# A change to a kernel

A Trainium2 kernel in raw Bass. Each change is traced through the code before it is run; then its result is given, and at the end why.

## The inputs

From the reference program:

~~~python
D_MODEL = 1024
BATCH = 1
SEQ = 1024
DEPTH = 1
CHUNK = 64
Q_BLOCK = 2 * CHUNK
D_MIX = D_MODEL
ATTN_HEADS = 8
HEAD_DIM = 64
D_ATTN = ATTN_HEADS * HEAD_DIM
D_CONV = D_MIX - D_ATTN
CONV_WIDTH = 3
N_EXPERTS = 32
TOP_K = 4
D_EXPERT = D_MODEL
SWIGLU_LIMIT = 7.0
SWIGLU_ALPHA = 1.702
MOE_BLOCK = 128
N_MOD = 6
EPS = 1e-6
SPLITS = (D_ATTN, 2 * D_ATTN, 3 * D_ATTN, 3 * D_ATTN + ATTN_HEADS,
          3 * D_ATTN + ATTN_HEADS + D_CONV, 3 * D_ATTN + ATTN_HEADS + 2 * D_CONV)
D_IN_PROJ = 3 * D_ATTN + ATTN_HEADS + 3 * D_CONV
kernel_name = "hybrid_fox_shortconv_moe_adaln"
_drawn_inputs = setup_inputs
def setup_inputs(seed: int = 0) -> dict:
    key = jax.random.key(seed)
    ks = jax.random.split(key, 20)
    L, D = DEPTH, D_MODEL
    nrm = jax.random.normal
    return {
        "x": nrm(ks[0], (BATCH, SEQ, D), jnp.float32),
        "c": nrm(ks[1], (BATCH, D), jnp.float32),
        "w_ada": nrm(ks[2], (L, D, N_MOD * D), jnp.float32) * (0.5 * D ** -0.5),
        "b_ada": nrm(ks[3], (L, N_MOD * D), jnp.float32) * 0.01,
        "norm1_w": 1.0 + 0.1 * nrm(ks[4], (L, D), jnp.float32),
        "w_in": nrm(ks[5], (L, D, D_IN_PROJ), jnp.float32) * D ** -0.5,
        "b_forget": 3.0 + 0.5 * nrm(ks[6], (L, ATTN_HEADS), jnp.float32),
        "q_norm_w": 1.0 + 0.1 * nrm(ks[7], (L, HEAD_DIM), jnp.float32),
        "k_norm_w": 1.0 + 0.1 * nrm(ks[8], (L, HEAD_DIM), jnp.float32),
        "conv_w": nrm(ks[9], (L, CONV_WIDTH, D_CONV), jnp.float32) * CONV_WIDTH ** -0.5,
        "attn_out_norm_w": 1.0 + 0.1 * nrm(ks[10], (L, D_ATTN), jnp.float32),
        "conv_out_norm_w": 1.0 + 0.1 * nrm(ks[11], (L, D_CONV), jnp.float32),
        "w_out": nrm(ks[12], (L, D_MIX, D), jnp.float32) * D_MIX ** -0.5,
        "norm2_w": 1.0 + 0.1 * nrm(ks[13], (L, D), jnp.float32),
        "w_router": nrm(ks[14], (L, D, N_EXPERTS), jnp.float32) * D ** -0.5,
        "b_router": nrm(ks[15], (L, N_EXPERTS), jnp.float32) * 0.01,
        "w_gate_up": nrm(ks[16], (L, N_EXPERTS, D, 2 * D_EXPERT), jnp.float32) * D ** -0.5,
        "b_gate_up": nrm(ks[17], (L, N_EXPERTS, 2 * D_EXPERT), jnp.float32) * 0.01,
        "w_down": nrm(ks[18], (L, N_EXPERTS, D_EXPERT, D), jnp.float32) * D_EXPERT ** -0.5,
        "b_down": nrm(ks[19], (L, N_EXPERTS, D), jnp.float32) * 0.01,
    }
def setup_inputs(seed=0):
    import zlib
    import numpy as np
    out = dict(_drawn_inputs(seed))
    spreads = {}
    factors = {'b_ada': 3.027,
     'q_norm_w': 3.563,
     'k_norm_w': 3.945,
     'b_router': 6.101,
     'b_gate_up': 29.273,
     'b_down': 35.677}
    for name, (base, spread) in spreads.items():
        noise = np.random.default_rng([zlib.crc32(name.encode()), seed]).standard_normal(out[name].shape)
        drawn = base * np.exp(spread * noise) if base else spread * noise
        out[name] = __import__('jax').numpy.asarray(drawn.astype(out[name].dtype))
    for name, factor in factors.items():
        out[name] = (out[name] * factor).astype(out[name].dtype)
    return out
~~~

## The kernel

This version passes the check below. Parts that the changes do not touch are left out, as marked.

~~~python
import math
from contextlib import ExitStack
import concourse.bass as bass
from concourse import mybir
ALU = mybir.AluOpType
ACT = mybir.ActivationFunctionType
AX_X = mybir.AxisListType.X
F32 = mybir.dt.float32
F32R = mybir.dt.float32r
BF16 = mybir.dt.bfloat16
I32 = mybir.dt.int32
U32 = mybir.dt.uint32
P = 128
EPS = 1e-6
NEG = -(2.0 ** 100)
class Chain:
    def __init__(self, eng, sem, start=0):
        self.eng, self.sem, self.start, self.n = eng, sem, start, 0
    def link(self, ins):
        ins.then_inc(self.sem, 1)
        self.n += 1
        self.eng.wait_ge(self.sem, self.start + self.n)
class Shared:
# ... lines 24 to 30 left out
    def settle(self, eng):
        eng.sem_inc(self.idle, 1)
# ... lines 33 to 35 left out
def shared(nc, ctx, a):
    s = Shared()
    s.T, s.D = a["x"].shape[1], a["x"].shape[2]
    s.NT, s.KT = s.T // P, s.D // P
    s.H, s.HD = a["b_forget"].shape[1], a["q_norm_w"].shape[1]
    s.DA, s.DC = s.H * s.HD, a["conv_w"].shape[2]
    s.CT = s.DC // P
    s.E, s.TOPK = a["w_gate_up"].shape[1], 4
# ... lines 44 to 46 left out
    def sb(name, shape, dt, stack=ctx):
        return stack.enter_context(nc.sbuf_tensor(name, shape, dt))
    s.sb = sb
# ... lines 50 to 58 left out
    s.list_d = dram("list_d", [s.E * s.T, 3], I32)
# ... lines 60 to 69 left out
    s.psum = ctx.enter_context(nc.psum_tensor("psum", [P, 8, 512], F32))
    return s
def project_block(nc, s, a):
    T, D, NT, KT, CT, H, HD, HALF = s.T, s.D, s.NT, s.KT, s.CT, s.H, s.HD, s.HALF
    SW = 256
    PIECE = 2
    NP = KT // PIECE
    psum = s.psum
# ... lines 78 to 82 left out
    for base, kind in ((0, "q"), (DA, "k")):
# ... lines 84 to 90 left out
    for j, (kind, col, w, t0) in enumerate(slabs):
# ... lines 92 to 103 left out
    with ExitStack() as ctx:
        def sb(name, shape, dt, stack=ctx):
            return stack.enter_context(nc.sbuf_tensor(name, shape, dt))
# ... lines 107 to 163 left out
        def store_q(eng, k):
            j, kind, _, h, tile = units[qk_units[k]]
# ... lines 166 to 175 left out
        def conv_square(eng, y):
            eng.wait_ge(csq_ok, y + 1)
            nc.tensor.matmul(psum[:, 6 + y % 2, :], chanmean[:, :], sq[y % 2][:, :], start=(y < 2),
                             stop=(y >= 2 * CT - 2), skip_group_check=True).then_inc(cms_mm, 1)
        def mod_columns(eng, r):
            eng.wait_ge(modrow_ok, r + 1)
            for q in range(SW // P):
                mm = nc.tensor.matmul(psum[:, 4, r * (SW // P) + q:r * (SW // P) + q + 1],
                                      mod_row[r % 2][:, q * P:(q + 1) * P], s.ones_row[:, 0:1],
                                      start=True, stop=True)
            mm.then_inc(cols_mm, 1)
        with nc.Block() as block:
            @block.sync
            def _(sp):
# ... lines 190 to 205 left out
            def _(pool):
# ... lines 207 to 215 left out
                for c, base in ((1, T), (2, s.TOPK * T)):
                    own.link(nc.gpsimd.iota(nolist[:, :, c:c + 1].rearrange("p (a n) c -> p a (n c)", n=P),
                                            pattern=[[0, s.E * T // P // P], [1, P]], base=base,
                                            channel_multiplier=0))
# ... lines 220 to 223 left out
                col = lambda v, n: v.rearrange("a (k p) -> p (a k)", p=n)
# ... lines 225 to 232 left out
                pool.dma_start(s.list_d.rearrange("(p n) a -> p n a", p=P), nolist[:, :, :]).then_inc(nolist_st, 16)
                for k, n in enumerate(qk_units):
# ... lines 235 to 237 left out
                    nc.gpsimd.tensor_tensor(sq[k % 2][:, :], qraw[k % 2][:, :], qraw[k % 2][:, :],
                                            ALU.mult).then_inc(sq_ok, 1)
# ... lines 240 to 243 left out
                for m, n in enumerate(v_units):
                    j, _, _, i, t0 = units[n]
# ... lines 246 to 260 left out
                for k in range(2 * CT):
# ... lines 262 to 265 left out
                    nc.gpsimd.tensor_tensor(sq[k % 2][:, :], s.convn[:, ct, h * HALF:(h + 1) * HALF],
                                            s.convn[:, ct, h * HALF:(h + 1) * HALF], ALU.mult).then_inc(csq_ok, 1)
# ... lines 268 to 273 left out
            def _(act):
# ... lines 275 to 349 left out
                for h in range(2):
                    act.wait_ge(cms_mm, 2 * CT - 1 + h)
                    root(NQK + h, 6)
            @block.vector
            def _(dve):
# ... lines 355 to 358 left out
                nc.vector.tensor_tensor(s.csilu[:, :], cT[:, :], ce[:, 0:KT], ALU.mult).then_inc(csilu_ok, 1)
                def xn(i):
# ... lines 361 to 363 left out
                    nc.vector.tensor_scalar(xin[:, i, :], xin[:, i, :], rs[:, NT + i:NT + i + 1], None,
                                            ALU.mult).then_inc(xnorm, 1)
# ... lines 366 to 368 left out
                for r in range(NADA):
# ... lines 370 to 372 left out
                    nc.vector.tensor_tensor(mod_row[r % 2][:, :], psum[0:1, r % 4, 0:SW],
                                            brow[:, r * SW:(r + 1) * SW], ALU.add).then_inc(modrow_ok, 1)
# ... lines 375 to 378 left out
                nc.vector.scalar_tensor_tensor(gain1[:, :], psum[:, 4, KT:2 * KT], 1.0, n1w[:, :],
                                               ALU.add, ALU.mult).then_inc(mod_ok, 1)
# ... lines 381 to 388 left out
                def h_lo(n):
                    u, kt = n // KT, n % KT
# ... lines 391 to 394 left out
                for u in range(2):
                    for kt in range(KT):
# ... lines 397 to 400 left out
                        nc.vector.tensor_scalar(h32[n % 2][:, :], psum[:, 5 + n % 3, :], gain1[:, kt:kt + 1],
                                                shift1[:, kt:kt + 1], ALU.mult, ALU.add).then_inc(h32_ok, 1)
# ... lines 403 to 406 left out
                def norm_qk(k):
# ... lines 408 to 413 left out
                    nc.vector.scalar_tensor_tensor(stage[k % 2][:, :], qraw[k % 2][:, :], qkw[:, w:w + 1],
                                                   rstd[k % 2][:, :], ALU.mult, ALU.mult).then_inc(qn_ok, 1)
                k = m = 0
                for n, (j, kind, ct, h, tile) in enumerate(units):
# ... lines 418 to 430 left out
                    elif kind == "f":
# ... lines 432 to 434 left out
                        nc.vector.tensor_scalar(fz[:, :], src[0:H, :], bf[:, 0:1], None, ALU.add).then_inc(fz_ok, 1)
# ... lines 436 to 470 left out
                dve.wait_ge(csq_ok, 2 * CT)
# ... lines 472 to 479 left out
            def _(pe):
                pe.wait_ge(csilu_ok, 1)
                pe.wait_ge(consts, 1)
                for r in range(NADA):
# ... lines 484 to 486 left out
                    for k in range(KT):
                        mm = nc.tensor.matmul(psum[0:1, r % 4, 0:SW], s.csilu[:, k:k + 1], raw[r % 2][:, k, :],
                                              start=(k == 0), stop=(k == KT - 1))
                    mm.then_inc(ada_mm, 1)
# ... lines 491 to 493 left out
                def turn_x(n):
                    u, kt = n // KT, n % KT
                    if n >= 3:
                        pe.wait_ge(h32_ok, n - 2)
                    for t in range(4):
                        mm = nc.tensor.transpose(psum[:, 5 + n % 3, t * P:(t + 1) * P],
                                                 xin[:, 4 * u + t, kt * P:(kt + 1) * P], s.ident[:, :])
                    mm.then_inc(hT_mm, 1)
# ... lines 502 to 507 left out
                for n, (j, kind, ct, h, tile) in enumerate(units):
# ... lines 509 to 517 left out
                    steps = [(x_, w_, kt) for kt in range(KT) for x_, w_ in ((hhi, whi), (hhi, wlo), (hlo, whi))]
                    for q, (hx, wx, kt) in enumerate(steps):
                        st, sp_ = q == 0, q == len(steps) - 1
                        if kind == "v":
                            mm = nc.tensor.matmul(psum[:, n % 4, 0:SW], hx[:, kt, h * P:(h + 1) * P],
                                                  wx[j % 2][:, kt, :], start=st, stop=sp_)
                        else:
                            mm = nc.tensor.matmul(psum[:, n % 4, :], wx[j % 2][:, kt, ct * P:(ct + 1) * P],
                                                  hx[:, kt, h * HALF:(h + 1) * HALF], start=st, stop=sp_)
                    mm.then_inc(unit_mm, 1)
# ... lines 528 to 538 left out
                conv_square(pe, 2 * CT - 1)
def attention_block(nc, s, a):
    T, D, NT, KT, H, HD = s.T, s.D, s.NT, s.KT, s.H, s.HD
    psum = s.psum
    QB = 4
    NU = H * NT // QB
    chunks = [(u, kt) for u in range(NU) for kt in range(QB * (u % 2 + 1))]
    NCH = len(chunks)
    BLOCKS = H * NT
    R = 4
    PW = 2048
    NPIECE = 4 * D // PW * KT
    TB, OB = 4, 7
    def first(c):
        u, kt = chunks[c]
        return max(0, kt - QB * (u % 2))
# ... lines 555 to 565 left out
    def copied(c):
        u, kt = chunks[c]
        return u - 1 if kt == 1 and u else None
    def finished(c):
        u, kt = chunks[c]
        return u - 1 if kt == 3 and u else None
# ... lines 572 to 578 left out
    with ExitStack() as ctx:
        def sb(name, shape, dt):
            return ctx.enter_context(nc.sbuf_tensor(name, shape, dt))
# ... lines 582 to 609 left out
        with nc.Block() as block:
            @block.sync
            def _(sp):
# ... lines 613 to 635 left out
            def _(pool):
# ... lines 637 to 639 left out
                nc.gpsimd.affine_select(out=mask32[:, :], in_=mask32[:, :], compare_op=ALU.is_ge, fill=-NEG, base=0,
                                        pattern=[[-1, P]], channel_multiplier=1).then_inc(mask_ok, 1)
# ... lines 642 to 649 left out
                for r in range(NPIECE):
# ... lines 651 to 653 left out
                    own.link(nc.gpsimd.tensor_tensor(wp[r % 2][:, :], wp[r % 2][:, :],
                                                     s.csilu[:, k:k + 1].broadcast_to([P, PW]), ALU.mult))
                    own.link(nc.gpsimd.tensor_tensor(s.modacc[:, cols], s.modacc[:, cols], wp[r % 2][:, :], ALU.add))
# ... lines 657 to 659 left out
            def _(act):
# ... lines 661 to 691 left out
            def _(dve):
# ... lines 693 to 703 left out
                def finish(u):
# ... lines 705 to 710 left out
                    nc.vector.tensor_tensor(s.attn[:, i0:i0 + QB, h * HD:(h + 1) * HD],
                                            psum[:, bank, 0:QB * HD].rearrange("p (a n) -> p a n", n=HD),
                                            rl[:, n0:n0 + QB].rearrange("p (a n) -> p a n", n=1)
                                            .broadcast_to([P, QB, HD]), ALU.mult).then_inc(o_ok, 1)
# ... lines 715 to 727 left out
            def _(pe):
# ... lines 729 to 733 left out
                def scores(n):
# ... lines 735 to 742 left out
                    for c0 in range(0, L, 512):
# ... lines 744 to 748 left out
                        mm = nc.tensor.matmul(to, q2[g][:, rows], k2[g][:, c0:c0 + w], start=False, stop=not diag)
                        if diag:
                            mm = nc.tensor.matmul(to[:, w - P:w], s.ident_r[:, :], s.mask[:, :],
                                                  start=False, stop=True)
                    mm.then_inc(s_mm, 1)
                def turn(c):
                    u, kt = chunks[c]
# ... lines 756 to 759 left out
                    for j in range(j0, QB):
                        mm = nc.tensor.transpose(psum[:, TB + r % 3, (j - j0) * P:(j - j0 + 1) * P],
                                                 probs(NT * h + QB * (u % 2) + j)[:, kt * P:(kt + 1) * P], s.ident[:, :])
                    mm.then_inc(pt_mm, 1)
                def values(c):
                    u, kt = chunks[c]
                    h, at = u // 2, first(c) * P
                    g = h % 2
                    if kt == 0:
# ... lines 769 to 772 left out
                    last = kt == QB * (u % 2 + 1) - 1
                    pe.wait_ge(ptlo_ok, c + 1)
                    for part in (pthi, ptlo):
                        mm = nc.tensor.matmul(psum[:, OB, at:QB * P], vhl[g][:, kt, :], part[c % R][:, 0:QB * P - at],
                                              start=(kt == 0 and part is pthi), stop=(last and part is ptlo),
                                              skip_group_check=True)
                    mm.then_inc(pv_mm, 1)
                def fold_out(u):
# ... lines 781 to 783 left out
                    for j in range(QB):
                        mm = nc.tensor.matmul(psum[:, TB + r % 3, j * HD:(j + 1) * HD], outT[u % 2][:, j * P:(j + 1) * P],
                                              fold[:, :], start=True, stop=True)
                    mm.then_inc(fold_mm, 1)
# ... lines 788 to 801 left out
def mixer_block(nc, s, a):
    T, D, NT, KT, CT, E, K4 = s.T, s.D, s.NT, s.KT, s.CT, s.E, s.TOPK
    psum = s.psum
    SL = 512
    NS = D // SL
    PIECE = 2
    NP = KT // PIECE
    with ExitStack() as ctx:
        def sb(name, shape, dt):
            return ctx.enter_context(nc.sbuf_tensor(name, shape, dt))
        sem = s.semaphores(nc)
        wraw = s.slab
        whi = [sb(f"c_whi{i}", [P, KT, SL], F32R) for i in range(NS)]
        wlo = [sb(f"c_wlo{i}", [P, KT, SL], F32R) for i in range(NS)]
# ... lines 816 to 825 left out
        cthi = [sb(f"c_cthi{i}", [P, CT, P], F32R) for i in range(2)]
        ctlo = [sb(f"c_ctlo{i}", [P, CT, P], F32R) for i in range(2)]
# ... lines 828 to 830 left out
        st = [sb(f"c_st{i}", [P, 8], F32) for i in range(2)]
        lg = sb("c_lg", [P, E], F32)
        top, topi = sb("c_top", [P, 8], F32), sb("c_topi", [P, 8], U32)
        topf, topsum = sb("c_topf", [P, K4], F32), sb("c_topsum", [P, 2 * NT], F32)
        hot, hotpos = sb("c_hot", [P, K4, E], F32), sb("c_hotpos", [P, K4, E], F32)
        pos, slotf = sb("c_pos", [P, E], F32), sb("c_slotf", [P, 2 * K4], F32)
        sel = [sb(f"c_sel{i}", [P, E], BF16) for i in range(2)]
# ... lines 838 to 846 stand in the diff
        whi_ok, wlo_ok = sem("c_whi_ok"), sem("c_wlo_ok")
        consts, pool_own = sem("c_consts"), sem("c_pool_own")
        bc_mm, bc_ok, gain_ok = sem("c_bc_mm"), sem("c_bc_ok"), sem("c_gain_ok")
        assq, an_ok, at_mm, athi_ok, at_ok = sem("c_assq"), sem("c_an_ok"), sem("c_at_mm"), sem("c_athi_ok"), sem("c_at_ok")
        y_mm, x1_ok, ssq2, xn2_ok = sem("c_y_mm"), sem("c_x1_ok"), sem("c_ssq2"), sem("c_xn2_ok")
        x1_st, xn_st = [sem(f"c_x1_st{i}") for i in range(2)], [sem(f"c_xn_st{i}") for i in range(2)]
        h2_mm, h2_ok, lg_mm, sel_ok, pos_mm, slot_ok = (sem("c_" + n) for n in (
            "h2_mm", "h2_ok", "lg_mm", "sel_ok", "pos_mm", "slot_ok"))
        list_st = [sem(f"c_list_st{i}") for i in range(2)]
        cnt_mm, dve_own = sem("c_cnt_mm"), sem("c_dve_own")
# ... lines 857 to 870 stand in the diff
        def past(t, n):
            return not isinstance(t, int) or t >= n
        with nc.Block() as block:
            @block.sync
            def _(sp):
                for dst, src in ((n2bc[:, :], a["norm2_w"].broadcast_to([P, D])),
                                 (awbc[:, :], a["attn_out_norm_w"].broadcast_to([P, s.DA])),
# ... lines 878 to 880 left out
                for j in range(1, NS):
# ... lines 882 to 884 left out
                def step(t, b):
                    i, b = t + 1, 1 - b
                    if not there(i):
                        return
                    if past(i, 2):
                        sp.wait_ge(xn2_ok, i - 1)
                        s.settle(sp)
                        sp.wait_ge(x1_st[b], 8 * (i - b))
                    sp.dma_start(xt[b][:, :], a["x"][0, bass.ds(i * P, P), :]).then_inc(x_in[b], 16)
                steps(sp, step)
                sp.wait_ge(wlo_ok, NP * NS)
# ... lines 896 to 900 left out
                sp.dma_start(s.topw_d[0:T * K4, :].rearrange("(t p r) a -> p t (r a)", p=P, r=K4),
# ... lines 902 to 905 left out
            def _(pool):
                own = Chain(pool, pool_own)
                ones32, tri32 = dump[:, 0:P], dump[:, P:2 * P]
                own.link(nc.gpsimd.memset(dump[:, 0:2 * P], 1.0))
                own.link(nc.gpsimd.affine_select(out=tri32, in_=tri32, compare_op=ALU.is_gt, fill=0.0, base=0,
                                                 pattern=[[1, P]], channel_multiplier=-1))
                own.link(nc.gpsimd.tensor_copy(tri[:, :], tri32))
                own.link(nc.gpsimd.tensor_copy(ones_bf[:, :], ones32))
# ... lines 914 to 933 stand in the diff
            def _(act):
                def split(j):
                    if j:
                        act.wait_ge(w_in, 16 * j)
                    for q in range(NP):
                        part = slice(PIECE * q, PIECE * (q + 1))
                        nc.scalar.activation(whi[j][:, part, :], wraw[:, part, :], ACT.Copy).then_inc(whi_ok, 1)
# ... lines 941 to 946 left out
                def mean_square(i, b):
                    if past(i, 1):
                        act.wait_ge(assq, i)
                    nc.scalar.activation(adump[:, :], s.attn[:, bass.ds(i, 1), :].rearrange("p a n -> p (a n)"),
# ... lines 951 to 954 left out
                    nc.scalar.activation(cthi[b][:, :, :], s.convn[:, :, bass.ds(i * P, P)], ACT.Copy).then_inc(athi_ok, 1)
                def attention_hi(i, b):
                    act.wait_ge(at_mm, i + 1)
                    nc.scalar.activation(athi[b][:, :], psum[:, 4, :], ACT.Copy).then_inc(athi_ok, 1)
                def h2(i, b):
                    act.wait_ge(xn2_ok, i + 1)
                    act.dma_start(s.xn_d[bass.ds(i * P, P), :], xn2[b][:, :]).then_inc(xn_st[b], 16)
# ... lines 962 to 964 left out
                def x1_square(i, b):
                    act.wait_ge(x1_ok, i + 1)
                    act.dma_start(s.acc_d[bass.ds(i * P, P), :], xt[b][:, :]).then_inc(x1_st[b], 16)
                    if past(i, 1):
                        act.wait_ge(ssq2, i)
                    nc.scalar.activation(dump[:, :], xt[b][:, :], ACT.Square, accum_out=st[b][:, 3:4]).then_inc(ssq2, 1)
                    act.wait_ge(ssq2, i + 1)
                    nc.scalar.activation(st[b][:, 4:5], st[b][:, 3:4], ACT.Sqrt, bias=s.eps[:, :],
                                         scale=1.0 / D).then_inc(xrs_ok, 1)
# ... lines 974 to 988 stand in the diff
                    act.wait_ge(xn_st[b], 16 * NT // 2)
            @block.vector
            def _(dve):
                for j in range(NS):
                    for q in range(NP):
                        part = slice(PIECE * q, PIECE * (q + 1))
                        dve.wait_ge(whi_ok, NP * j + q + 1)
                        nc.vector.tensor_tensor(wlo[j][:, part, :], wraw[:, part, :],
                                                whi[j][:, part, :].bitcast(F32), ALU.subtract).then_inc(wlo_ok, 1)
                    if j == 0:
# ... lines 999 to 1001 left out
                        nc.vector.scalar_tensor_tensor(gain2[:, :], psum[:, 6:8, :].rearrange("p b n -> p (b n)"), 1.0,
                                                       n2bc[:, :], ALU.add, ALU.mult).then_inc(gain_ok, 1)
                dve.wait_ge(bc_ok, 3)
                dve.wait_ge(gain_ok, 1)
                def attention_norm(i, b):
# ... lines 1007 to 1010 left out
                    nc.vector.scalar_tensor_tensor(an[b][:, :], s.attn[:, bass.ds(i, 1), :].rearrange("p a n -> p (a n)"),
                                                   row[:, 2:3], awbc[:, :], ALU.mult, ALU.mult).then_inc(an_ok, 1)
                    dve.wait_ge(athi_ok, 2 * i + 1)
                    nc.vector.tensor_tensor(ctlo[b][:, :, :], s.convn[:, :, bass.ds(i * P, P)],
                                            cthi[b][:, :, :].bitcast(F32), ALU.subtract).then_inc(at_ok, 1)
                def attention_lo(i, b):
                    dve.wait_ge(athi_ok, 2 * i + 2)
                    nc.vector.tensor_tensor(atlo[b][:, :], psum[:, 4, :], athi[b][:, :].bitcast(F32),
                                            ALU.subtract).then_inc(at_ok, 1)
                def residual(i, b):
                    dve.wait_ge(y_mm, i + 1)
                    if past(i, 2):
                        dve.wait_ge(xn_st[b], 8 * (i - b))
                    y = psum[:, 2 * b:2 * b + 2, :].rearrange("p b n -> p (b n)")
                    nc.vector.tensor_tensor(xn2[b][:, :], y, gate1[:, :], ALU.mult).then_inc(gated, 1)
                    dve.wait_ge(gated, i + 1)
                    dve.wait_ge(x_in[b], 8 * (i - b) + 16)
                    nc.vector.tensor_tensor(xt[b][:, :], xn2[b][:, :], xt[b][:, :], ALU.add).then_inc(x1_ok, 1)
                def norm2(i, b):
# ... lines 1030 to 1033 left out
                    own.link(nc.vector.scalar_tensor_tensor(xn2[b][:, :], xt[b][:, :], row[:, 5:6], gain2[:, :],
                                                            ALU.mult, ALU.mult))
                    nc.vector.tensor_tensor(xn2[b][:, :], xn2[b][:, :], shift2[:, :], ALU.add).then_inc(xn2_ok, 1)
                def choose(i, b):
                    own = Chain(dve, choose_own, CHOOSE * i)
                    dve.wait_ge(lg_mm, i + 1)
                    own.link(nc.vector.tensor_tensor(lg[:, :], psum[:, 7, 0:E], brbc[:, :], ALU.add))
                    s.settle(dve)
                    own.link(nc.vector.max(top[:, :], lg[:, :]))
                    s.settle(dve)
                    own.link(nc.vector.max_index(topi[:, :], top[:, :], lg[:, :]))
                    own.link(nc.vector.tensor_copy(topf[:, :], topi[:, 0:K4]))
                    nc.vector.tensor_scalar(s.topw_all[:, bass.ds(i, 1), :].rearrange("p a r -> p (a r)"),
                                            top[:, 0:K4], top[:, 0:1], None, ALU.subtract)
                    for r in range(K4):
                        ins = nc.vector.tensor_scalar(hot[:, r, :], iota_e[:, :], topf[:, r:r + 1], None, ALU.is_equal)
                    own.link(ins)
                    nc.vector.tensor_tensor(hotpos[:, 0, :], hot[:, 0, :], hot[:, 1, :], ALU.add)
                    own.link(nc.vector.tensor_tensor(hotpos[:, 1, :], hot[:, 2, :], hot[:, 3, :], ALU.add))
                    nc.vector.tensor_tensor(sel[b][:, :], hotpos[:, 0, :], hotpos[:, 1, :], ALU.add).then_inc(sel_ok, 1)
                    assert own.n == CHOOSE
                def place(i, b):
# ... lines 1056 to 1068 stand in the diff
                            dve.wait_ge(list_st[b], 8 * K4 * (i - b))
                            s.settle(dve)
# ... lines 1071 to 1083 stand in the diff
                    if there(t + 1):
                        attention_norm(t + 1, 1 - b)
# ... lines 1086 to 1097 stand in the diff
                own.link(nc.vector.tensor_reduce(topsum[:, 0:NT], s.topw_all[:, :, :], AX_X, ALU.add))
                own.link(nc.vector.reciprocal(topsum[:, NT:2 * NT], topsum[:, 0:NT]))
                own.link(nc.vector.tensor_tensor(s.topw_all[:, :, :], s.topw_all[:, :, :],
                                                 topsum[:, NT:2 * NT].rearrange("p (t a) -> p t a", a=1)
                                                 .broadcast_to([P, NT, K4]), ALU.mult))
# ... lines 1103 to 1109 stand in the diff
                    own.link(nc.vector.tensor_scalar(more, n, float(g * s.GB), None, ALU.is_gt))
                    own.link(nc.vector.tensor_tensor(groups, groups, more, ALU.add))
                own.link(nc.vector.tensor_tensor_scan(ends, ones_e, groups, 0.0, ALU.mult, ALU.add))
                own.link(nc.vector.memset(s.table[:, :, :], 0))
                own.link(nc.vector.tensor_copy(s.table[:, 0, 1:E + 1], ends))
                own.link(nc.vector.tensor_copy(s.table[:, 1, 0:E], n))
            @block.tensor
            def _(pe):
                for g, at in enumerate((0, 3 * D, D, 2 * D)):
                    for h in range(2):
                        mm = nc.tensor.matmul(psum[:, 2 * g + h, :], s.ones_all[:, :],
                                              s.modacc[:, at + h * 512:at + (h + 1) * 512], start=True, stop=True)
                    mm.then_inc(bc_mm, 1)
                pe.wait_ge(wlo_ok, NS * NP)
                pe.wait_ge(bc_ok, 3)
                pe.wait_ge(gain_ok, 1)
                def turn_attention(i, b):
                    pe.wait_ge(an_ok, i + 1)
                    if past(i, 1):
                        pe.wait_ge(at_ok, 2 * i)
# ... lines 1130 to 1148 stand in the diff
                        pe.wait_ge(h2_ok, i)
                    for k in range(KT):
                        mm = nc.tensor.transpose(psum[:, 5 + k // 4, (k % 4) * P:(k % 4 + 1) * P],
                                                 xn2[b][:, k * P:(k + 1) * P], s.ident[:, :])
                    mm.then_inc(h2_mm, 1)
                def logits(i, b):
                    pe.wait_ge(h2_ok, i + 1)
                    if past(i, 1):
                        pe.wait_ge(sel_ok, i)
                    for k in range(KT):
                        mm = nc.tensor.matmul(psum[:, 7, 0:E], h2T[b][:, k, :], wr[:, k, :],
                                              start=(k == 0), stop=(k == KT - 1))
                    mm.then_inc(lg_mm, 1)
                def positions(i, b):
                    pe.wait_ge(sel_ok, i + 1)
                    nc.tensor.matmul(psum[:, 7, 64:64 + E], tri[:, :], sel[b][:, :], start=True, stop=False)
                    nc.tensor.matmul(psum[:, 7, 64:64 + E], ones_bf[:, :], sel_before[:, :],
# ... lines 1166 to 1185 stand in the diff
    psum = s.psum
    F = a["w_down"].shape[2]
    SL, GB = 512, s.GB
    GU, DN = 2 * F // SL, D // SL
    NRAW, NW = 6, 4
    KH = KT // 2
    LIMIT, ALPHA = 7.0, 1.702
    CAP = LIMIT / (1.0 + math.exp(-ALPHA * LIMIT))
# ... lines 1194 to 1197 left out
    with ExitStack() as ctx:
        def sb(name, shape, dt):
            return ctx.enter_context(nc.sbuf_tensor(name, shape, dt))
# ... lines 1201 to 1207 left out
        entry = [sb(f"d_entry{b}", [P, 3], I32) for b in range(2)]
        roww = [sb(f"d_roww{b}", [P, 1], F32) for b in range(2)]
        rowt = [sb(f"d_rowt{b}", [P, 1], F32) for b in range(2)]
        dest = [sb(f"d_dest{b}", [P, 1], I32) for b in range(2)]
        dest_next = [sb(f"d_dest_next{b}", [P, 1], I32) for b in range(2)]
        two = sb("d_two", [1, 1], I32)
# ... lines 1214 to 1225 left out
        rowi = sb("d_rowi", [P, P], I32)
        colf, coli = sb("d_colf", [P, E], F32), sb("d_coli", [P, E], I32)
# ... lines 1228 to 1239 left out
        at_mm, athi_ok, at_ok, dn_mm, y_ok = (sem("d_" + n) for n in ("at_mm", "athi_ok", "at_ok", "dn_mm", "y_ok"))
# ... lines 1241 to 1257 left out
        def groups(eng, body, wants_two=True):
            with eng.Fori(0, E) as e:
                gs = eng.value_load(s.table[0:1, 0, bass.ds(e, 1)], min_val=0, max_val=2 * E)
                ge = eng.value_load(s.table[0:1, 0, bass.ds(e + 1, 1)], min_val=1, max_val=2 * E)
                n = eng.value_load(s.table[0:1, 1, bass.ds(e, 1)], min_val=0, max_val=T)
# ... lines 1263 to 1279 left out
        with nc.Block() as block:
            @block.sync
            def _(sp):
# ... lines 1283 to 1286 left out
                def load(e, g, n):
                    j, h = HALVES[n]
                    vacated(g, n)
                    if j < GU:
                        at = (j % 2) * F + (j // 2) * SL
                        src = gu[bass.ds(e, 1), h, :, :, at:at + SL]
                    else:
                        at = (j - GU) * SL
                        src = dn[bass.ds(e, 1), h, :, :, at:at + SL]
# ... lines 1296 to 1321 left out
            def _(pool):
                own = Chain(pool, pool_own)
                for b in range(2):
                    own.link(nc.gpsimd.iota(dest_next[b][:, :], pattern=[[0, 1]], base=T, channel_multiplier=1))
# ... lines 1326 to 1329 left out
                def fetch(b, e, gs, g):
                    at = slot_row(pool, e, gs, g, b)
                    pool.dma_start(entry[b][:, :], s.list_d[bass.ds(at, P), :]).then_inc(entry_in[b], 16)
                def gather(b, g, real):
                    pool.wait_ge(entry_in[b], 16 * (g + 1))
                    s.settle(pool)
                    if real:
                        pool.indirect_dma_start(out=xg[b][:, :], out_offset=None, in_=s.xn_d[:, :],
                                                in_offset=bass.IndirectOffsetOnAxis(ap=entry[b][:, 0:1], axis=0)
# ... lines 1339 to 1341 left out
                def weigh(b):
                    pool.indirect_dma_start(out=rowt[b][:, :], out_offset=None, in_=s.topw_d[:, :],
                                            in_offset=bass.IndirectOffsetOnAxis(ap=entry[b][:, 2:3], axis=0)
                                            ).then_inc(roww_in[b], 16)
                def store(g):
                    pool.wait_ge(y_ok, Y_CRED + 2 * DN * g)
                    def scatter(b):
                        pool.indirect_dma_start(out=s.acc_d[:, :],
                                                out_offset=bass.IndirectOffsetOnAxis(ap=dest[b][:, :], axis=0),
                                                in_=yst[b][:, :], in_offset=None, compute_op=ALU.add
                                                ).then_inc(y_st[b], 16)
                    s.settle(pool)
# ... lines 1354 to 1359 left out
                def stored(g):
                    for b in range(2):
                        pool.wait_ge(y_st[b], ST_CRED + 16 * g)
                    s.settle(pool)
                def aim(own):
                    for b in range(2):
                        own.link(nc.gpsimd.tensor_copy(dest[b][:, :], dest_next[b][:, :]))
                        s.settle(pool)
                def setup():
                    own.link(nc.gpsimd.memset(rowi[:, :], -1))
                    own.link(nc.gpsimd.iota(rowi[0:E, :], pattern=[[0, P]], base=0, channel_multiplier=1))
                    own.link(nc.gpsimd.iota(rowi[E:2 * E, :], pattern=[[0, P]], base=0, channel_multiplier=1))
                    own.link(nc.gpsimd.tensor_copy(rowe[:, :], rowi[:, :]))
                    own.link(nc.gpsimd.iota(coli[:, :], pattern=[[1, E]], base=0, channel_multiplier=0))
# ... lines 1374 to 1381 left out
                def body(e, gs, g, blocks):
# ... lines 1383 to 1391 left out
                    for b in range(2):
                        own.link(nc.gpsimd.tensor_copy(dest_next[b][:, :], entry[b][:, 1:2]))
                        s.settle(pool)
                    store(g)
                    own.link(nc.gpsimd.memset(two[:, :], blocks - 1))
                    for b in range(2):
                        pool.wait_ge(roww_in[b], 16 * (g + 1))
                        s.settle(pool)
                        own.link(nc.gpsimd.tensor_copy(roww[b][:, :], rowt[b][:, :]))
                        s.settle(pool)
                    pool.sem_inc(roww_ok, 1)
                    for b in range(2):
                        pool.wait_ge(xg_in[b], 16 * (g + 1))
                        pool.wait_ge(xt_mm[b], 2 * (g + 1))
                        s.settle(pool)
# ... lines 1407 to 1415 left out
                s.settle(pool)
                pool.sem_inc(added, 1)
            @block.scalar
            def _(act):
# ... lines 1420 to 1472 left out
            def _(dve):
# ... lines 1474 to 1487 left out
                def times_sigmoid(g, i, b, sh):
                    dve.wait_ge(sg_ok, pair_count(g, i, b, sh))
                    nc.vector.scalar_tensor_tensor(glu[b][:, :], psum[:, 2 * ((2 * i) % 3) + b, :], LIMIT, sg[b][:, :],
                                                   ALU.min, ALU.mult).then_inc(glu_ok, sh)
# ... lines 1492 to 1495 left out
                def activated(g, i, b, sh):
                    dve.wait_ge(glu_ok, pair_count(g, i, b, sh))
                    dve.wait_ge(up_ok, UP_CRED + pair_count(g, i, b, sh))
                    nc.vector.scalar_tensor_tensor(act_t[b][:, :], glu[b][:, :], CAP, up[b][:, :],
                                                   ALU.min, ALU.mult).then_inc(act_ok, sh)
                def turned(g, i, b, sh):
                    dve.wait_ge(athi_ok, pair_count(g, i, b, sh))
                    nc.vector.tensor_tensor(atlo[b][:, 4 * i:4 * i + 4, :].rearrange("p k n -> p (k n)"),
                                            psum[:, 6 + b, :],
                                            athi[b][:, 4 * i:4 * i + 4, :].rearrange("p k n -> p (k n)").bitcast(F32),
                                            ALU.subtract).then_inc(at_ok, sh)
                def output(g, jd, b, sh):
# ... lines 1508 to 1511 left out
                    nc.vector.scalar_tensor_tensor(yst[b][:, cols], psum[:, 2 * ((GU + jd) % 3) + b, :],
                                                   roww[b][:, 0:1], s.gate2[:, cols], ALU.mult,
                                                   ALU.mult).then_inc(y_ok, sh)
                def body(e, gs, g, blocks):
                    sh = 2 // blocks
                    dve.wait_ge(pick_free, g + 1)
                    nc.vector.tensor_scalar(pick[:, :], rowe[:, :], colf[:, bass.ds(e, 1)], None,
# ... lines 1519 to 1551 left out
                nc.vector.tensor_scalar(braw[0:2 * E, F:2 * F], braw[0:2 * E, F:2 * F], 1.0, None,
                                        ALU.add).then_inc(bup_ok, 1)
# ... lines 1554 to 1563 left out
            def _(pe):
# ... lines 1565 to 1567 left out
                def xt(b, count):
                    pe.wait_ge(xg_in[b], 16 * count)
                    for k in range(KT):
                        mm = nc.tensor.transpose(psum[:, 6 + k // KH, (k % KH) * P:(k % KH + 1) * P],
                                                 xg[b][:, k * P:(k + 1) * P], s.ident[:, :])
                        if k % KH == KH - 1:
                            mm.then_inc(xt_mm[b], 1)
                def turn(g, i, b, sh):
                    pe.wait_ge(act_ok, pair_count(g, i, b, sh))
                    for t in range(4):
                        mm = nc.tensor.transpose(psum[:, 6 + b, t * P:(t + 1) * P], act_t[b][:, t * P:(t + 1) * P],
                                                 s.ident[:, :])
                    mm.then_inc(at_mm, sh)
# ... lines 1581 to 1591 left out
                def half(g, n, b, sh, blocks):
# ... lines 1593 to 1598 left out
                    if j >= GU:
                        pe.wait_ge(at_ok, pair_count(g, h, b, sh))
                    def bias(last):
                        at = (j % 2) * F + (j // 2) * SL if j < GU else 2 * F + (j - GU) * SL
                        mm = nc.tensor.matmul(to, pick[:, :], bhl[:, at:at + SL], start=False, stop=last)
                        if j == GU + DN - 1 and b == blocks - 1:
                            mm.then_inc(pick_free, 1)
# ... lines 1606 to 1609 left out
                    for k in range(KH):
                        if b == 0 and k % 2 == 0:
                            pe.wait_ge(wlo_ok, RAW_CRED + 2 * NH * g + 2 * n + k // 2 + 1)
                        for q, (m_, w_) in enumerate(((hi, whi), (hi, wlo), (lo, whi))):
                            mm = nc.tensor.matmul(to, m_[b][:, KH * h + k, :], w_[n % NW][:, k, :],
                                                  start=(h == 0 and k == 0 and q == 0),
                                                  stop=(h == 1 and k == KH - 1 and q == 2 and j > 0))
                        if b == blocks - 1 and k % 2 == 1 and counted(n, k // 2):
                            mm.then_inc(w_free, 1)
                    if h == 1 and j == 0:
                        if b == 0:
                            pe.wait_ge(pick_ok, g + 1)
                        mm = bias(True)
                    if h == 1:
                        mm.then_inc(gu_mm if j < GU else dn_mm, sh)
                def body(e, gs, g, blocks):
# ... lines 1626 to 1634 left out
                    for n in range(2, NH):
# ... lines 1636 to 1641 left out
                        if n == 10:
                            pe.wait_ge(at_ok, 4 * g + 4)
# ... lines 1644 to 1685 left out
~~~

## The check

Each version is built for the chip and then run in the instruction-level simulator with its race detector on. The run must end, and the outputs must be finite and agree with the reference within bounds. A version can fail by a data race, a semaphore race, a deadlock, NaN or inf, wrong values, a read of memory that it has not written, or a refusal by the build. The simulator fills memory that was never written with NaN and refuses most reads of bytes that still belong to an earlier tile.

## Change 1, to the kernel above

~~~diff
--- before.py
+++ after.py
@@ -838,9 +838,8 @@
         sel_before = sb("c_sel_before", [P, E], BF16)
         tri, ones_bf = sb("c_tri", [P, P], BF16), sb("c_ones_bf", [P, P], BF16)
         iota_e = sb("c_iota_e", [P, E], F32)
-        entry = [[sb(f"c_entry{i}_{r}", [P, 3], I32) for r in range(K4)] for i in range(2)]
-        tokf = sb("c_tokf", [P, NT], F32)
-        slot = [[sb(f"c_slot{i}_{r}", [P, 1], I32) for r in range(K4)] for i in range(2)]
+        entry = sb("c_entry", [P, NT, K4, 3], I32)
+        slot = [sb(f"c_slot{i}", [P, K4], I32) for i in range(2)]
         cnt = sb("c_cnt", [1, 6 * E], F32)
         w_in, small_in, slab_in = sem("c_w_in"), sem("c_small_in"), sem("c_slab_in")
         x_in = [sem(f"c_x_in{i}") for i in range(2)]
@@ -857,14 +856,14 @@
         topw_ok, topw_st = sem("c_topw_ok"), sem("c_topw_st")
         tope_ok, ars_ok, xrs_ok, gated = sem("c_tope_ok"), sem("c_ars_ok"), sem("c_xrs_ok"), sem("c_gated")
         an_own, xn_own, choose_own, place_own = sem("c_an_own"), sem("c_xn_own"), sem("c_choose_own"), sem("c_place_own")
-        CHOOSE, PLACE = 6, 5
+        CHOOSE, PLACE = 6, 4
         def steps(eng, step):
             for t in range(-1, 3):
                 step(t, t % 2)
             with eng.Fori(0, (NT - 4) // 2) as q:
                 step(2 * q + 3, 1)
                 step(2 * q + 4, 0)
-            for t in range(NT - 1, NT + 3):
+            for t in range(NT - 1, NT + 2):
                 step(t, t % 2)
         def there(t):
             return not isinstance(t, int) or 0 <= t < NT
@@ -914,20 +913,18 @@
                 own.link(nc.gpsimd.memset(sel_before[:, :], 0.0))
                 own.link(nc.gpsimd.iota(hotpos[:, 0, :].bitcast(I32), pattern=[[1, E]], base=0, channel_multiplier=0))
                 own.link(nc.gpsimd.tensor_copy(iota_e[:, :], hotpos[:, 0, :].bitcast(I32)))
-                own.link(nc.gpsimd.iota(hotpos[:, 1, 0:NT].bitcast(I32), pattern=[[P, NT]], base=0, channel_multiplier=1))
-                own.link(nc.gpsimd.tensor_copy(tokf[:, :], hotpos[:, 1, 0:NT].bitcast(I32)))
+                for col in range(2):
+                    own.link(nc.gpsimd.iota(entry[:, :, :, col], pattern=[[P, NT], [0, K4]], base=0,
+                                            channel_multiplier=1))
+                own.link(nc.gpsimd.iota(entry[:, :, :, 2], pattern=[[K4 * P, NT], [1, K4]], base=0,
+                                        channel_multiplier=K4))
                 pool.sem_inc(consts, 1)
-                def step(t, b):
-                    i, b = t - 3, 1 - b
-                    if not there(i):
-                        return
+                for i in range(NT):
                     pool.wait_ge(slot_ok, i + 1)
-                    s.settle(pool)
                     for r in range(K4):
                         pool.indirect_dma_start(
-                            out=s.list_d[:, :], out_offset=bass.IndirectOffsetOnAxis(ap=slot[b][r][:, :], axis=0),
-                            in_=entry[b][r][:, :], in_offset=None).then_inc(list_st[b], 16)
-                steps(pool, step)
+                            out=s.list_d[:, :], out_offset=bass.IndirectOffsetOnAxis(ap=slot[i % 2][:, r:r + 1], axis=0),
+                            in_=entry[:, i, r, :], in_offset=None).then_inc(list_st[i % 2], 16)
                 for b in range(2):
                     pool.wait_ge(list_st[b], 16 * K4 * NT // 2)
             @block.scalar
@@ -974,15 +971,16 @@
                 def step(t, b):
                     if there(t + 1):
                         mean_square(t + 1, 1 - b)
-                        attention_hi(t + 1, 1 - b)
                     if there(t - 1):
                         h2(t - 1, 1 - b)
+                    if there(t + 1):
+                        attention_hi(t + 1, 1 - b)
                     if there(t):
                         x1_square(t, b)
                 act.wait_ge(gain_ok, 1)
                 act.wait_ge(consts, 1)
                 steps(act, step)
-                act.wait_ge(slot_ok, NT)
+                act.wait_ge(sel_ok, NT)
                 nc.scalar.activation(s.topw_all[:, :, :], s.topw_all[:, :, :], ACT.Exp).then_inc(tope_ok, 1)
                 for b in range(2):
                     act.wait_ge(x1_st[b], 16 * NT // 2)
@@ -1056,13 +1054,12 @@
                     own = Chain(dve, place_own, PLACE * i)
                     dve.wait_ge(pos_mm, i + 1)
                     own.link(nc.vector.tensor_copy(pos[:, :], psum[:, 7, 64:64 + E]))
-                    nc.vector.tensor_tensor(sel_before[:, :], sel_before[:, :], sel[b][:, :], ALU.add)
+                    if not (isinstance(i, int) and i == NT - 1):
+                        nc.vector.tensor_tensor(sel_before[:, :], sel_before[:, :], sel[b][:, :], ALU.add)
                     own.link(nc.vector.tensor_tensor(hotpos[:, :, :], hot[:, :, :],
                                                      pos[:, :].rearrange("p (a e) -> p a e", a=1).broadcast_to([P, K4, E]),
                                                      ALU.mult))
                     own.link(nc.vector.tensor_reduce(slotf[:, 0:K4], hotpos[:, :, :], AX_X, ALU.add))
-                    own.link(nc.vector.scalar_tensor_tensor(slotf[:, K4:2 * K4], topf[:, :], float(T), slotf[:, 0:K4],
-                                                            ALU.mult, ALU.add))
                     if not isinstance(i, int):
                         s.settle(dve)
                         with dve.If(i > 1):
@@ -1071,13 +1068,8 @@
                     elif i > 1:
                         dve.wait_ge(list_st[b], 8 * K4 * (i - b))
                         s.settle(dve)
-                    for r in range(K4):
-                        nc.vector.tensor_copy(slot[b][r][:, :], slotf[:, K4 + r:K4 + r + 1])
-                        nc.vector.tensor_copy(entry[b][r][:, 0:1], tokf[:, bass.ds(i, 1)])
-                        nc.vector.tensor_copy(entry[b][r][:, 1:2], tokf[:, bass.ds(i, 1)])
-                        ins = nc.vector.tensor_scalar(entry[b][r][:, 2:3], tokf[:, bass.ds(i, 1)], float(K4), float(r),
-                                                      ALU.mult, ALU.add)
-                    own.link(ins)
+                    own.link(nc.vector.scalar_tensor_tensor(slot[b][:, :], topf[:, :], float(T), slotf[:, 0:K4],
+                                                            ALU.mult, ALU.add))
                     dve.sem_inc(slot_ok, 1)
                     assert own.n == PLACE
                 def step(t, b):
@@ -1086,12 +1078,12 @@
                         attention_lo(t + 1, 1 - b)
                     if there(t):
                         residual(t, b)
-                    if there(t - 3):
-                        place(t - 3, 1 - b)
                     if there(t - 2):
-                        choose(t - 2, b)
+                        place(t - 2, b)
                     if there(t):
                         norm2(t, b)
+                    if there(t - 1):
+                        choose(t - 1, 1 - b)
                 steps(dve, step)
                 own = Chain(dve, dve_own)
                 dve.wait_ge(tope_ok, 1)
@@ -1103,7 +1095,7 @@
                 dve.sem_inc(topw_ok, 1)
                 dve.wait_ge(cnt_mm, 1)
                 n, more, groups, ends, ones_e = (cnt[:, k * E:(k + 1) * E] for k in range(5))
-                own.link(nc.vector.tensor_copy(n, psum[0:1, 7, 0:E]))
+                own.link(nc.vector.tensor_copy(n, psum[0:1, 0, 0:E]))
                 own.link(nc.vector.memset(groups, 1.0))
                 own.link(nc.vector.memset(ones_e, 1.0))
                 for g in range(1, T // s.GB):
@@ -1130,19 +1122,21 @@
                     for t in range(CT):
                         mm = nc.tensor.transpose(psum[:, 4, t * P:(t + 1) * P], an[b][:, t * P:(t + 1) * P], s.ident[:, :])
                     mm.then_inc(at_mm, 1)
-                def project(i, b):
-                    pe.wait_ge(at_ok, 2 * i + 2)
-                    if past(i, 2):
-                        pe.wait_ge(x1_ok, i - 1)
-                    for j in range(NS):
-                        for kt in range(KT):
+                def project(i, b, piece):
+                    if piece == 0:
+                        pe.wait_ge(at_ok, 2 * i + 2)
+                        if past(i, 2):
+                            pe.wait_ge(x1_ok, i - 1)
+                    for j, kts in (((0, range(KT)), (1, range(CT))), ((1, range(CT, KT)),))[piece]:
+                        for kt in kts:
                             k = kt % CT
                             hi = athi[b][:, k * P:(k + 1) * P] if kt < CT else cthi[b][:, k, :]
                             lo = atlo[b][:, k * P:(k + 1) * P] if kt < CT else ctlo[b][:, k, :]
                             for q, (m_, w_) in enumerate(((hi, whi), (hi, wlo), (lo, whi))):
                                 mm = nc.tensor.matmul(psum[:, 2 * b + j, :], m_, w_[j][:, kt, :],
                                                       start=(kt == 0 and q == 0), stop=(kt == KT - 1 and q == 2))
-                    mm.then_inc(y_mm, 1)
+                    if piece:
+                        mm.then_inc(y_mm, 1)
                 def turn_norm(i, b):
                     pe.wait_ge(xn2_ok, i + 1)
                     if past(i, 1):
@@ -1166,20 +1160,22 @@
                                      start=False, stop=True).then_inc(pos_mm, 1)
                 def step(t, b):
                     if there(t):
-                        project(t, b)
+                        project(t, b, 0)
+                    if there(t - 1):
+                        turn_norm(t - 1, 1 - b)
                     if there(t + 1):
                         turn_attention(t + 1, 1 - b)
+                    if there(t):
+                        project(t, b, 1)
                     if there(t - 1):
-                        turn_norm(t - 1, 1 - b)
+                        logits(t - 1, 1 - b)
                     if there(t - 2):
-                        logits(t - 2, b)
-                    if there(t - 3):
-                        positions(t - 3, 1 - b)
+                        positions(t - 2, b)
                 pe.wait_ge(consts, 1)
                 pe.wait_ge(small_in, 16 * 4)
                 steps(pe, step)
-                pe.wait_ge(slot_ok, NT)
-                nc.tensor.matmul(psum[:, 7, 0:E], ones_bf[:, :], sel_before[:, :], start=True,
+                nc.tensor.matmul(psum[:, 0, 0:E], ones_bf[:, :], sel_before[:, :], start=True, stop=False)
+                nc.tensor.matmul(psum[:, 0, 0:E], ones_bf[:, :], sel[(NT - 1) % 2][:, :], start=False,
                                  stop=True).then_inc(cnt_mm, 1)
 def expert_block(nc, s, a, out):
     T, D, KT, E = s.T, s.D, s.KT, s.E
~~~

### Trace

Step 1. Hunks in order.
- Buffers: `entry` becomes one `[P, NT, K4, 3]` I32 tensor, `slot` two `[P, K4]` tensors; `tokf` goes.
- `PLACE` 5 to 4; `steps` ends at t = NT+1.
- Pool: three iotas fill `entry`; an unrolled loop over i scatters on `list_st[i % 2]`; one settle goes.
- ACT: `h2` moves before `attention_hi`; Exp waits on `sel_ok`.
- `place`: the last `sel_before` add goes; `slot` is written by one instruction.
- DVE order: place(t-2), norm2(t), choose(t-1). The count is read from bank 0.
- PE: `project` splits in two; order is project 0, turn_norm(t-1), turn_attention(t+1), project 1, logits(t-1), positions(t-2). The count goes to bank 0 in two matmuls.

Step 2. Does the table hold the old values? `entry[:, :, :, col]` is [P, NT, K4]; pattern `[[P, NT], [0, K4]]` with multiplier 1 gives 128n + p, the token, in columns 0 and 1. Column 2 gives 512n + r + 4p = 4·token + r, as before. Three free dimensions at most, int32 in SBUF, no PSUM operand on Pool. Each iota is linked, so all bytes have landed before the Pool DMAs read them.

Step 3. Slot values: `topf*1024 + slotf` is at most 32767, exact in fp32, written to I32. Inputs are [P,4] SBUF tensors. `slot[i % 2][:, r:r+1]` has dim 0 stepping one row, the form that `entry[b][:, 0:1]` takes in the expert block. `entry[:, i, r, :]` is three contiguous words for each partition. The growth is a few hundred bytes at most.

Step 4. Link count in `place`: pos copy, hotpos, reduce, slot. That is 4, matching `PLACE`. The `sel_before` add is unlinked, so skipping it for the last trip leaves the count alone.

Step 5. Trip coverage with NT = 8: t = -1..2, then Fori q = 0,1 gives 3,4,5,6, then 7,8,9. place(t-2) reaches 7 at t = 9, choose(t-1) reaches 7 at t = 8. In the Fori, t+1 is at most 7 and t-2 at least 1, so the unconditional `there` is right. Parity: i = t-2 shares b, and t-1 takes 1-b. Pool's `i % 2` agrees.

Step 6. Can slot[b] be overwritten during a scatter? place(2) waits `list_st[0]` ≥ 8·4·2 = 64, exactly four DMAs of i = 0. The DMAs of i = 2 wait for `slot_ok` 3, which comes later, so no other increments can fill the count. In the middle, i = 5, b = 1: 128, those of 1 and 3. Last, i = 7: 192, those of 1, 3 and 5. The final Pool wait is 256 per b. `slot_ok` is raised after the linked slot write. Holds throughout.

Step 7. Is the removed Pool settle needed? It is only `eng.sem_inc(self.idle, 1)`; the wait on `slot_ok` remains in front of each group of DMAs in program order. The rest of the idle bookkeeping is left out; no printed line makes the data depend on it.

Step 8. Bank 7 is shared by logits (0:32) and positions (64:96). Could positions(i-1) write while choose(i) reads? PE step i+1 issues logits(i), then positions(i-1). choose(i) waits `lg_mm` i+1, which logits alone meets. But DVE step i+1 first runs place(i-1), which waits `pos_mm` i, so positions(i-1) has completed. Could logits(i+1) write while place(i-1) reads? It waits `sel_ok` i+1, raised by choose(i), after place(i-1)'s linked pos copy. positions(i) then sits behind logits(i+1) on PE. For i = 0, t = 1 has logits(0) and choose(0) only. For the end, t = 8 has logits(7), positions(6), place(6), choose(7); t = 9 has positions(7), place(7). No overlap exists. The flags: each logits `start=True` clears bits, not the stored positions, and no group is open across it.

Step 9. `hot` and `topf` are single buffers. choose(i) writes them at step i+1, place(i) reads at step i+2 before choose(i+1). place's last link waits for completion. `hotpos` is reused in the same order. sel[b] from choose(i) is next overwritten by choose(i+2) at step i+3, after place(i) had waited on `pos_mm`. The add that reads sel[b] precedes linked DVE work, and the VectorE queue is strict FIFO.

Step 10. `sel_before`: positions(i+1) waits `sel_ok` i+2, raised after place(i)'s add in step i+2, so it sees 0..i. place(i+1) writes only after `pos_mm` i+2. The final count uses `sel_before` with 0..6 plus sel[1], that of tile 7, whose `sel_ok` 8 positions(7) waited for on PE. place(7) writes neither. The total is right.

Step 11. Bank 0 for the count: its last reader is residual(6), earlier in DVE order than choose(7), and the `gated` wait proves its PSUM read finished. PE saw `sel_ok` 8. DVE's read waits `cnt_mm`. The pair uses start then stop, with no other group open.

Step 12. Split projection: piece 0 does bank 2b fully and bank 2b+1 for kt 0..CT-1; piece 1 does kt CT..KT-1 with no start, since `kt == 0` fails. Between them PE writes banks 5, 6 and 4 only, so the zero region of 2b+1 keeps its bits. Piece 1 raises `y_mm` once. Every kt is in one piece, in the same order. turn_attention(t+1) writes bank 4 after `at_ok` 2t+2; athi and atlo for t+1 are the other buffers. `y_mm` still marks the end of both pieces.

Step 13. Deadlock walk for middle t. project(t,0) needs attention_lo(t) and residual(t-2), of steps t-1 and t-2. turn_norm(t-1) needs norm2(t-1), step t-1, and h2(t-2). ACT h2(t-1) needs that turn_norm, already ahead of turn_attention. attention_hi(t+1) needs `at_mm`, from attention_norm(t+1), first in DVE step t. attention_lo, then residual(t), needs project piece 1, which waits on nothing else. logits(t-1) needs h2(t-1) and choose(t-2), step t-1. positions(t-2) needs the same choose. place(t-2), norm2(t) with x1_square(t), and choose(t-1) follow. No cycle.

Step 14. h2T reuse: h2(i) follows turn_norm(i), which PE issues after logits(i-2) of step i-1, and PE matmuls complete in program order. xn2[b]: residual(i) waits `y_mm` i+1, behind turn_norm(i-2), and `xn_st` for the store. Safe.

Step 15. Exp on `topw_all` waits `sel_ok` 8; choose(7)'s write of it precedes linked operations before that increment. place never touches the buffer, and DVE's tail waits `tope_ok`.

Step 16. Nothing found fails. The riskiest access is bank 7 with logits(i) and positions(i-1) adjacent; it is closed by `dve.wait_ge(pos_mm, i + 1)` in place before choose, and by `pe.wait_ge(sel_ok, i)`. Residual risk lies in the unseen idle bookkeeping and left-out waits. The forecast is a pass.

Verdict before the run: it passes the check (chance of passing: 85 in 100).

### Result

The version passed the check. It also gave the right result on a Trainium2 chip.

## Why change 1 passed

A near version failed with a data race:

~~~text
PsumBankConflict: PSUM bank conflict (core 0): DVE READ(psum) and the earlier PE WRITE(psum) both use PSUM bank 7, partitions 0-31, and nothing orders them: the earlier instruction is PE instruction #2930 and engine DVE is only synchronized with PE instructions through #2928.
Prior Instruction I-6717 :  PE Matmult out=[dt.float32@psum_set+3584:[[4096, 128], [1, 32]]] in=[dt.bfloat16@c_sel1_set:[[32, 128], [1, 32]], dt.bfloat16@c_ones_bf_set:[[128, 128], [1, 128]]] start_tensor_calc=False stop_tensor_calc=True tile_size=(128, 128) tile_position=(0, 0)  update:S[c_cnt_mm]++1
[cut]
~~~

From that version to this one:

~~~diff
--- before.py
+++ after.py
@@ -1096,5 +1096,5 @@
                 dve.wait_ge(cnt_mm, 1)
                 n, more, groups, ends, ones_e = (cnt[:, k * E:(k + 1) * E] for k in range(5))
-                own.link(nc.vector.tensor_copy(n, psum[0:1, 7, 0:E]))
+                own.link(nc.vector.tensor_copy(n, psum[0:1, 0, 0:E]))
                 own.link(nc.vector.memset(groups, 1.0))
                 own.link(nc.vector.memset(ones_e, 1.0))
@@ -1175,6 +1175,6 @@
                 pe.wait_ge(small_in, 16 * 4)
                 steps(pe, step)
-                nc.tensor.matmul(psum[:, 7, 0:E], ones_bf[:, :], sel_before[:, :], start=True, stop=False)
-                nc.tensor.matmul(psum[:, 7, 0:E], ones_bf[:, :], sel[(NT - 1) % 2][:, :], start=False,
+                nc.tensor.matmul(psum[:, 0, 0:E], ones_bf[:, :], sel_before[:, :], start=True, stop=False)
+                nc.tensor.matmul(psum[:, 0, 0:E], ones_bf[:, :], sel[(NT - 1) % 2][:, :], start=False,
                                  stop=True).then_inc(cnt_mm, 1)
 def expert_block(nc, s, a, out):
~~~

The count is the place most easily broken. The change drops `pe.wait_ge(slot_ok, NT)` before it, so after `positions(7)` PE issues the count matmuls at once, while DVE may still be in `place(7)` copying `psum[:, 7, 64:64 + E]`. `pos_mm` at 8 lets that copy begin but does not hold PE back.

With the count in bank 7 the near version failed there. The message names PE #2930, which updates `c_cnt_mm`, against a DVE read of bank 7 synchronized only through #2928. The DVE instruction is not named; it is likely that copy, and #2928 likely the last matmul of `positions(7)`. Columns 0:32 and 64:96 differ, but the PSUM skill page's rule, and the message's, is by bank and quadrant. In the earlier kernel the `slot_ok` wait ordered the pair.

`psum[:, 0, 0:E]` avoids it. Bank 0's last reader is `residual(6)`, whose read ends before `dve.wait_ge(gated, i + 1)` passes, ahead of `choose(7)`. PE took `sel_ok` 8 in `positions(7)` before the count. `residual(7)` uses banks 2 and 3. DVE reads the count only after `dve.wait_ge(cnt_mm, 1)`.

The trace in hindsight. Step 11 decided it, by ordering the bank 0 count after `residual(6)` through `sel_ok` 8. Recounts agree: trips 7, 8, 9 at the end, list counts 64, 128, 192 and 256, four links in `place`. Step 1 never lists the removed `pe.wait_ge(slot_ok, NT)`, and no step says what a count in bank 7 would have met; step 16 ranks the `logits` and `positions` pair as riskiest, while the near run failed at the count. Step 7 rested on left-out lines (the idle bookkeeping); the passing run and the right result on the chip settle it for this version.

To carry over. When a wait before a final PSUM matmul is removed, list every engine read of that whole bank still possibly in flight, whatever its columns, and find the wait that orders each before the write.
